# Two-layer decoder with windowed pooling, retention heads and gated embedding projections

A Trainium2 kernel in raw Bass, and a series of changes to it. Each change is traced through the code, then its result is given.

Each of the two layers is a sequence of weight streams: `uq`, `kv` and `gt` for each of four heads, then four `out` and four `pg` streams. In a stream the PE walks 16 slices of 128 rows and accumulates five tiles in `acc`, using three matmuls per slice and tile over high and low parts of activations and weights. ScalarE and VectorE convert operands, empty `acc` as `EMPTIED_BY` assigns, and run small jobs keyed to the slice number; the PE has such jobs too, and most of its results pass through the two alternating `side` banks. Counting semaphores order the engines: `w_lo` and `w_used` for weights, `acc_ready` and `acc_out` for the accumulators, `side_ready` and `side_free` for the side banks, and others for buffers such as `stage`, `Z` and `X`.

## The inputs

The reference program's inputs, by name, type and shape:

~~~text
x_prompt: float32 [1, 512, 2048]
x_sample: float32 [8, 16, 2048]
p_prompt: float32 [2, 1, 512, 256]
p_sample: float32 [2, 8, 16, 256]
state_pool: float32 [2, 8, 15, 1024]
state_ret: float32 [2, 8, 4, 256, 256]
g_mix: float32 [2, 2048]
w_in: float32 [2, 2048, 6144]
w_pool: float32 [2, 4, 256, 256]
pool_scale: float32 [2, 1024]
g_gn: float32 [2, 1024]
w_out: float32 [2, 2048, 2048]
g_ple: float32 [2, 2048]
w_pg: float32 [2, 2048, 2048]
w_ple: float32 [2, 256, 2048]
g_final: float32 [2048]
~~~

## The kernel

This version passes the check below. Parts that the changes do not touch are left out, as marked.

~~~python
from contextlib import ExitStack
import concourse.bass as bass
from concourse import mybir
F32 = mybir.dt.float32
F32R = mybir.dt.float32r
ALU = mybir.AluOpType
ACT = mybir.ActivationFunctionType
P = 128
D = 2048
DEPTH = 2
NPT = 4
NP = NPT * P
NT = NPT + 1
TOK = NT * P
SB, SL = 8, 16
HEADS = 4
DH = 256
HIST = 15
WINDOWS = (2, 4, 8, 16)
PAST = 128
PLE = 256
NW = 512
KT = D // P
PAIRS = KT // 2
EPS, GN_EPS = 1e-6, 1e-5
RET0 = HEADS * DH
G_OUT = D // NW
KINDS = ("uq", "kv", "gt") * HEADS + ("out",) * G_OUT + ("pg",) * G_OUT
G_LAYER = len(KINDS)
SEGMENTS = {"uq": slice(0, 3, 2), "kv": slice(3, 5), "gt": slice(1, 6, 4)}
Q_OUT, Q_PG = HEADS * 3, HEADS * 3 + G_OUT
K_PLAIN = tuple(range(KT))
K_OUT = (0, 1, 2, 3, 4, 5, 8, 9, 10, 11, 12, 13, 6, 7, 14, 15)
K_PG = (0, 1, 2, 3, 4, 5, 8, 9, 10, 11, 6, 7, 12, 13, 14, 15)
ORDERS = (K_PG, K_OUT, K_PG)
def order_of(q):
    n = q % G_LAYER
    return K_PG if n == 0 or n >= Q_PG else K_OUT if n >= Q_OUT else K_PLAIN
EMPTIED_BY = {"uq": "VVAAA", "kv": "AAAAA", "gt": "VVVVA", "out": "VVVVV", "pg": "VVVVA"}
# ... lines 40 to 67 left out
EMPTIED = emptied()
UNIT = side_units()
def ready(*key):
    return UNIT[key] + 1
def freed(*key):
    return UNIT[key] + 3
def count(q, t):
    return EMPTIED[q, t][1]
TAIL = 16
C_MASKP, C_MASKS, C_BANDS, C_HISTS = (i * P for i in range(4))
C_INV = 4 * P
C_D = C_INV + TAIL
C_D2 = C_D + NT
C_VP = C_D2 + NT
C_GP, C_GS = C_VP + 1, C_VP + 2
C_KS = C_GS + 1
C_HEAD = C_KS + 1
PC = (0, KT, 2 * KT)
PC_LAYER = 3 * KT
PC_FIN = DEPTH * PC_LAYER
STREAMS = (0, 4, 2, 6, 1, 5, 3, 7)
BLOCK = 2 * SL
STACK = 3 * SL
STACK_BASE = 64
X_GROUPS = ((0, 2), (2, 4), (4, 8), (8, 12), (12, 16))
H_NEW = 2 * (G_OUT - 1) + NT
UPOOL = 16 * (SB + 1)
def build(nc, a):
    with ExitStack() as ctx:
        def sb(name, shape, dt=F32):
            return ctx.enter_context(nc.sbuf_tensor(name, shape, dt))
        def shared(first, second):
            with nc.sbuf_tensor(*first) as one_tensor:
                pass
            return one_tensor, sb(*second)
        def psum(name, shape):
            return ctx.enter_context(nc.psum_tensor(name, shape, F32))
        def sem(name):
            return ctx.enter_context(nc.semaphore(name))
        HT = sb("HT", [P, KT, NP])
        HS = sb("HS", [P, D])
# ... lines 109 to 113 left out
        Z = sb("Z", [P, NT, NW])
        qT, pT_hi = shared(("qT", [P, 2, TOK], F32), ("pT_hi", [P, 2, TOK], F32R))
        kT, pT_lo = shared(("kT", [P, 2, TOK], F32), ("pT_lo", [P, 2, TOK], F32R))
        ST = sb("ST", [P, NT, P])
        Sp = sb("Sp", [P, 2, DH])
        vd = sb("vd", [P, 2, DH])
        XF, X = shared(("XF", [P, 4, NW], F32), ("X", [P, 4, NW], F32R))
# ... lines 121 to 156 left out
        def o_tokens(h):
            return HT[:, HEADS * 2 + 2 * h:HEADS * 2 + 2 * h + 2].rearrange("p a n -> p (a n)") \
                .rearrange("p (t c) -> p t c", t=NPT)
# ... lines 160 to 162 left out
        kv_parts = nc.dram_tensor("kv_parts", [P, 3, NW], F32, kind="Internal").ap()
        hresT = nc.dram_tensor("h_residual_t", [P, KT, NP], F32, kind="Internal").ap()
        hresS = nc.dram_tensor("h_residual_s", [P, D], F32, kind="Internal").ap()
# ... lines 166 to 204 left out
        def settle(e):
            e.sem_inc(settled, 1)
        def load_x(e, c):
            k = slice(*X_GROUPS[c])
            e.dma_start(HT[:, k], a["x_t"][:, k, 0:NP]).then_inc(x_in[c], 16)
            e.dma_start(xs[:, k], a["x_t"][:, k, NP:TOK]).then_inc(x_in[c], 16)
        def x_group(k):
            return next(c for c, (first, end) in enumerate(X_GROUPS) if first <= k < end)
# ... lines 213 to 242 left out
        def _(po):
# ... lines 244 to 252 left out
            def rsqrt(n):
                po.wait_ge(ms_done, n)
                settle(po)
                nc.gpsimd.tensor_tensor(rstd[:], ms[:], mhalf[:], ALU.pow).then_inc(rstd_done, 1)
            for l in range(DEPTH):
# ... lines 258 to 286 left out
                    def store_state(b):
                        po.wait_ge(side_free, freed("ds", l, h, b))
                        settle(po)
                        po.dma_start(nst_v[l, STREAMS[b], h], Ss[:, b % 4]).then_inc(s_out[b % 4], 16)
# ... lines 291 to 315 left out
                for g in range(G_OUT):
# ... lines 317 to 321 left out
                    k = slice(4 * g, 4 * g + 4)
                    po.dma_start(Z[:, 0:NPT], hresT[:, k] if l else a["x_t"][:, k, 0:NP]).then_inc(res_in, 16)
                    po.dma_start(Z[:, NPT], (hresS if l else xs_v)[:, g * NW:(g + 1) * NW]).then_inc(res_in, 16)
                for j in range(2):
# ... lines 326 to 347 left out
        def _(ac):
            def load_table(n, func):
                ac.wait_ge(tables, n)
                nc.scalar.activation(primer[:], primer[:], func).then_inc(tables, 1)
# ... lines 352 to 362 left out
            def conv_hi(c, i):
# ... lines 364 to 369 left out
                else:
                    last_q = l * G_LAYER + (0, Q_OUT, Q_PG)[part] - 1
                    ac.wait_ge(w_used, last_q * PAIRS + order_of(last_q).index(k) // 2 + 3)
                    if part == 0:
# ... lines 374 to 381 left out
            def t_hi(l, part, j):
# ... lines 383 to 388 left out
                last.then_inc(t_high, 1)
            def stream(q, jobs=lambda s: None):
                for s in range(KT):
                    if s % 2 == 0:
                        hi(q * PAIRS + s // 2 + 1)
                    jobs(s)
            def square(nn, k):
                j = nn * KT + k
                if k >= 2:
                    ac.wait_ge(sq_added, j - 1)
                nc.scalar.activation(stage[:, k % 2], HT[:, k], ACT.Square).then_inc(sq_done, 1)
            def square_sample(nn, g):
                ac.wait_ge(sq_added, nn * KT + 4 * g + 3)
                nc.scalar.activation(stage[:, 0], HS[:, g * NW:(g + 1) * NW], ACT.Square, accum_out=ssq[:, g:g + 1]) \
                    .then_inc(ssq_done, 1)
            def squares(nn, g, s, first):
# ... lines 405 to 410 left out
            def wait_acc(q, t):
                if t < NPT:
                    ac.wait_ge(acc_ready, q * NPT + t + 1)
                else:
                    ac.wait_ge(w_used, q * PAIRS + PAIRS + 2)
            def empty(q, t, out, func=ACT.Copy, scale=1.0):
                wait_acc(q, t)
                nc.scalar.activation(out, acc[:, t], func, scale=scale).then_inc(acc_out["A"], 1)
# ... lines 419 to 422 left out
            for l in range(DEPTH):
# ... lines 424 to 434 left out
                def kv_and_gates(h, extra=lambda s: None):
# ... lines 436 to 442 left out
                    def kv_jobs(s):
# ... lines 444 to 449 left out
                        if s == 14:
                            spread_q(1)
                    stream(q, kv_jobs)
                    ac.wait_ge(pooled, hh + 1)
                    ac.wait_ge(q_rot, hh + 1)
# ... lines 455 to 458 left out
                    def decayed_chunk(c):
                        if c >= 2:
                            ac.wait_ge(side_ready, ready("d", l, h, c - 2))
                        nc.scalar.activation(vd[:, c % 2], Z[:, c, DH:NW], ACT.Copy,
                                             scale=head[:, C_VP:C_VP + 1]).then_inc(vd_in, 1)
                    def split_kv():
                        ac.wait_ge(rot_done, hh * (NT + 1) + NT + 1)
                        if hh:
                            ac.wait_ge(hs_mix, hh)
                        nc.scalar.activation(kv_hi[:, 0:DH], Z[:, NPT, 0:DH], ACT.Copy, scale=head[:, C_KS:C_KS + 1])
                        nc.scalar.activation(kv_hi[:, DH:NW], Z[:, NPT, DH:NW], ACT.Copy).then_inc(kv_split, 1)
                    def write_kv():
                        ac.wait_ge(kv_split, hh * 2 + 2)
                        if hh:
                            ac.wait_ge(kv_stacked, hh * 32)
                        k, v = slice(0, DH), slice(DH, NW)
                        for dst, part, cols in ((slice(0, 2), 0, k), (slice(0, 3, 2), 0, v),
                                                (slice(1, 2), 1, v), (slice(2, 3), 1, k)):
                            n = len(range(*dst.indices(3)))
                            ac.dma_start(kv_parts[:, dst, cols],
                                         stage[:, part, cols].unsqueeze(1).to_broadcast([P, n, DH])) \
                                .then_inc(kv_written, 16)
                    def stack_kv():
                        ac.wait_ge(kv_written, hh * 64 + 64)
                        for i in range(2):
                            ac.dma_start(X[i * STACK_BASE:i * STACK_BASE + STACK].bitcast(F32),
                                         kv_parts[i * (P // 2):(i + 1) * (P // 2)]
                                         .rearrange("(b j) i c -> (j i) b c", j=SL)).then_inc(kv_stacked, 16)
                    def gate_jobs(s):
                        if s == 0:
                            ac.wait_ge(head_in, hh * 48 + 48)
                            ac.wait_ge(acc_out["A"], count(q, NPT))
                        for c in {0: (0, 1), 8: (2,), 11: (3,)}.get(s, ()):
                            decayed_chunk(c)
                        if s in (3, 4, 6):
                            {3: split_kv, 4: write_kv, 6: stack_kv}[s]()
                        extra(s)
                    stream(q + 1, gate_jobs)
                    for t in range(NPT):
                        ac.wait_ge(acc_out["V"], count(q + 1, t))
                        nc.scalar.activation(Z[:, t], Z[:, t], ACT.Silu).then_inc(silu_done, 1)
                    empty(q + 1, NPT, stage[:, 0], ACT.Silu, rstd[:, NPT:NT])
                def first_jobs(s):
                    if l == 0:
                        if s + 3 < KT:
                            conv_hi(0, s + 3)
                        if s == 8:
# ... lines 506 to 519 left out
                    else:
# ... lines 521 to 524 left out
                        if s == 4:
                            ac.wait_ge(gated, l * G_OUT * NT)
                        squares(2 * l, G_OUT - 1, s, 4)
                        if s == 15:
                            load_table(2 * l + 1, ACT.Silu)
                stream(l * G_LAYER, first_jobs)
                ac.wait_ge(rstd_done, 2 * l + 1)
                heads_uq(0)
                for h in range(HEADS - 1):
                    kv_and_gates(h)
                    stream(l * G_LAYER + 3 * h + 3)
                    heads_uq(h + 1)
                def last_gate_jobs(s):
# ... lines 538 to 553 left out
                def later_out_jobs(s, g):
# ... lines 555 to 558 left out
                    if g == G_OUT - 1:
# ... lines 560 to 563 left out
                        if s == 13:
                            t_hi(l, 2, 0)
                stream(l * G_LAYER + Q_OUT, out_jobs)
                for g in range(1, G_OUT):
                    stream(l * G_LAYER + Q_OUT + g, lambda s: later_out_jobs(s, g))
                def split_wple(g):
                    ac.wait_ge(wple_in, (l * G_OUT + g + 1) * 16)
# ... lines 571 to 575 left out
                def pg_jobs(s):
# ... lines 577 to 580 left out
                    if s == 3:
                        ac.wait_ge(acc_out["V"], count(l * G_LAYER + Q_PG - 1, NPT))
                    squares(2 * l + 1, G_OUT - 1, s, 3)
                    if s == 8:
                        split_wple(0)
                    if s == 15:
                        load_table(2 * l + 2, ACT.Sigmoid)
                def later_pg_jobs(s, g):
                    if s == 0:
                        split_wple(g)
                    if s == 4:
                        ac.wait_ge(h_new, H_NEW * l + 2 * g)
                        ac.wait_ge(gated, (l * G_OUT + g) * NT)
                    squares(2 * l + 2, g - 1, s, 4)
                    if g == G_OUT - 1 and l + 1 < DEPTH:
                        if 2 <= s < 14:
                            conv_hi(3 * l + 3, s - 2)
                        if s == 13:
                            t_hi(l + 1, 0, 0)
                def gates(g):
                    q, n = l * G_LAYER + Q_PG + g, (l * G_OUT + g) * NT
                    for t in range(NPT):
                        ac.wait_ge(acc_out["V"], count(q, t))
                        nc.scalar.activation(stage[:, t % 2], stage[:, t % 2], ACT.Sigmoid).then_inc(sig_done, 1)
                    ac.wait_ge(gated, n + 3)
                    empty(q, NPT, stage[:, 0], ACT.Sigmoid, rstd[:, NPT:NT])
                stream(l * G_LAYER + Q_PG, pg_jobs)
                ac.wait_ge(rstd_done, 2 * l + 2)
                gates(0)
                for g in range(1, G_OUT):
                    stream(l * G_LAYER + Q_PG + g, lambda s: later_pg_jobs(s, g))
                    gates(g)
            for t in range(NPT):
                ac.wait_ge(h_new, H_NEW * (DEPTH - 1) + 6 + t + 1)
                nc.scalar.activation(last_sq[t], HT[:, 12 + t], ACT.Square).then_inc(sq_done, 1)
            ac.wait_ge(h_new, H_NEW * DEPTH)
            nc.scalar.activation(vd[:].rearrange("p a b -> p (a b)"), HS[:, D - NW:D], ACT.Square,
# ... lines 618 to 622 left out
        def _(ve):
# ... lines 624 to 627 left out
                def __init__(self, s):
                    self.s, self.n = s, 0
                def __call__(self, ins):
                    ins.then_inc(self.s, 1)
                    self.n += 1
                def wait(self):
                    ve.wait_ge(self.s, self.n)
# ... lines 635 to 642 left out
            def residue(out, whole, k, col, lead):
                return nc.vector.scalar_tensor_tensor(out=out, in0=whole, scalar=par[:, col + k:col + k + 1],
                                                      in1=lead.bitcast(F32), op0=ALU.mult, op1=ALU.subtract)
            def conv_lo(c, i):
# ... lines 647 to 649 left out
                if c == 0:
                    residue(Alo[:, k, NP:TOK], xs[:, k], k, col, Ahi[:, k, NP:TOK])
                residue(Alo[:, k, 0:NP], HT[:, k], k, col, Ahi[:, k, 0:NP]).then_inc(a_lo, 1)
            def t_lo(l, part, j):
                ve.wait_ge(t_high, (3 * l + part - 1) * 4 + j + 1)
# ... lines 655 to 658 left out
                last.then_inc(side_free, 1)
            def stream(q, jobs=lambda s: None):
                for s in range(KT):
                    if s % 2 == 0:
                        lo(q * PAIRS + s // 2 + 1)
                    jobs(s)
            def evac(key, write):
                ve.wait_ge(side_ready, ready(*key))
                write(side[:, UNIT[key] % 2]).then_inc(side_free, 1)
            def copy(dst):
                return lambda bank: nc.vector.tensor_copy(
                    dst, bank[:, 0:dst.free_size()] if len(dst.shape) == 2 else
                    bank[:, 0:dst.free_size()].rearrange("p (a b) -> p a b", a=dst.shape[1]))
            def add_square(nn, k):
                j = nn * KT + k
                ve.wait_ge(sq_done, j + 1)
                if k == 0:
                    nc.vector.tensor_copy(sqacc, stage[:, 0]).then_inc(sq_added, 1)
                else:
                    ve.wait_ge(sq_added, j)
                    nc.vector.tensor_tensor(sqacc, sqacc, stage[:, k % 2], ALU.add).then_inc(sq_added, 1)
            def mean_square(nn):
                evac(("sum", nn), copy(msum[:, 0:NPT]))
# ... lines 682 to 695 left out
            def rstd_rows(nn):
                evac(("row", nn), copy(rstd_row[:]))
                ve.wait_ge(side_free, freed("row", nn))
            def rotate(n, t, off, q):
# ... lines 700 to 709 left out
                nc.vector.tensor_tensor(z[:, 1], tA[:, 1], tB[:, 0], ALU.add).then_inc(rot_done, 1)
            def scaled(q, t, out):
                ve.wait_ge(acc_ready, q * NPT + t + 1)
                nc.vector.tensor_tensor(out, acc[:, t], rstd_row[:], ALU.mult).then_inc(acc_out["V"], 1)
# ... lines 714 to 717 left out
            for l in range(DEPTH):
# ... lines 719 to 743 left out
                def heads_uq(h):
                    q = l * G_LAYER + 3 * h
                    for t in range(2):
                        scaled(q, t, Z[:, t])
# ... lines 748 to 757 left out
                if l == 0:
                    ve.wait_ge(rope_in, 16)
                def kv_and_gates(h, extra=lambda s: None):
                    hh, q = l * HEADS + h, l * G_LAYER + 3 * h + 1
                    out_cols = slice(RET0 + h * DH, RET0 + (h + 1) * DH)
# ... lines 763 to 821 left out
                    def normalize(t, bank):
                        gn(nc.vector.bn_stats(st6[:, t], bank[:, 0:DH]))
                        return nc.vector.tensor_copy(oT[:, t] if t < NPT else HS[:, out_cols], bank[:, 0:DH])
                    def aggregate(t):
                        gn.wait()
                        settle(ve)
                        gn(nc.vector.bn_aggr(mv[:, t], st6[:, t]))
                    def output(c):
                        evac(("o", l, h, c), lambda bank: normalize(c, bank))
                        aggregate(c)
# ... lines 832 to 857 left out
                    def gate_jobs(s):
                        for t in {0: (0, 1), 1: (2, 3), 2: (4,)}.get(s, ()):
                            rotate(hh * (NT + 1) + 1 + t, t, 0, q)
                        if s == 3:
                            evac(("k", l, h, 0), copy(kT[:, 0, 0:NP]))
                            evac(("k", l, h, 1), copy(kT[:, 1, 0:NP]))
                        if s == 4:
                            evac(("k", l, h, 2), copy(kT[:, :, NP:TOK]))
                            ve.wait_ge(kv_split, hh * 2 + 1)
                            nc.vector.scalar_tensor_tensor(
                                out=kv_lo[:, 0:DH], in0=Z[:, NPT, 0:DH], scalar=head[:, C_KS:C_KS + 1],
                                in1=kv_hi[:, 0:DH].bitcast(F32), op0=ALU.mult, op1=ALU.subtract)
                            nc.vector.tensor_tensor(kv_lo[:, DH:NW], Z[:, NPT, DH:NW],
                                                    kv_hi[:, DH:NW].bitcast(F32), ALU.subtract).then_inc(kv_split, 1)
                        if s == 5:
                            evac(("sc", l, h, 0), lambda bank: nc.vector.tensor_tensor(
                                ST[:, 0:NPT], bank.rearrange("p (c n) -> p c n", c=NPT),
                                head[:, C_MASKP:C_MASKP + P].unsqueeze(1).to_broadcast([P, NPT, P]), ALU.mult))
                        if s == 6:
                            evac(("sc", l, h, 1), lambda bank: nc.vector.tensor_tensor(
                                ST[:, NPT], bank[:, 0:P], head[:, C_MASKS:C_MASKS + P], ALU.mult))
                            output(0)
                        if s == 7:
                            update(0)
                        for b in {8: (0, 1), 9: (2, 3)}.get(s, ()):
                            update_stream(b)
                        if s == 10:
                            output(1)
                            update(1)
                        if s == 11:
                            output(2)
                        if s == 12:
                            update(2)
                        if s == 13:
                            output(3)
                            update(3)
                            ve.wait_ge(os_ready, hh + 1)
                            normalize(NPT, osb).then_inc(os_free, 1)
                            aggregate(NPT)
                        if s == 14:
                            row_variance()
                        for b in {12: (4,), 13: (5,), 14: (6, 7)}.get(s, ()):
                            update_stream(b)
                        if s == 15:
                            finish_norm()
                        extra(s)
                    stream(q + 1, gate_jobs)
                    for t in range(NPT):
                        scaled(q + 1, t, Z[:, t])
                    for i in range(2):
                        ve.wait_ge(silu_done, hh * NPT + i + 1)
# ... lines 909 to 911 left out
                    ve.wait_ge(acc_out["A"], count(q + 1, NPT))
                    nc.vector.tensor_tensor(both, both, stage[:, 0].rearrange("p (a b) -> p a b", a=2), ALU.mult) \
                        .then_inc(hs_mix, 1)
                for h in range(HEADS - 1):
                    kv_and_gates(h)
                    stream(l * G_LAYER + 3 * h + 3, lambda s: turned_output(h, s))
                    heads_uq(h + 1)
                def last_gate_jobs(s):
# ... lines 920 to 945 left out
                def later_out_jobs(s, g):
# ... lines 947 to 950 left out
                    if g == G_OUT - 1:
# ... lines 952 to 955 left out
                        if s == 13:
                            t_lo(l, 2, 0)
                stream(l * G_LAYER + Q_OUT, out_jobs)
                add_residual(0)
                for g in range(1, G_OUT):
                    stream(l * G_LAYER + Q_OUT + g, lambda s: later_out_jobs(s, g))
                    add_residual(g)
                def ple(g, i):
                    evac(("ple", l, g, i), copy(Z[:, i]))
                def split_wple(g):
                    ve.wait_ge(wple_high, l * G_OUT + g + 1)
                    nc.vector.tensor_tensor(wple_lo, wple, wple_hi.bitcast(F32), ALU.subtract).then_inc(wple_low, 1)
                def gate_ple(g):
                    q, n = l * G_LAYER + Q_PG + g, l * G_OUT + g
                    ve.wait_ge(side_free, freed("ple", l, g, NT - 1))
                    def gated_tile(t):
                        if t < NPT:
                            ve.wait_ge(sig_done, n * NPT + t + 1)
                        else:
                            ve.wait_ge(acc_out["A"], count(q, NPT))
                        nc.vector.tensor_tensor(Z[:, t], stage[:, t % 2], Z[:, t], ALU.mult).then_inc(gated, 1)
                    if g:
                        ve.wait_ge(ssq_done, (2 * l + 2) * G_OUT + g)
                    else:
                        ve.wait_ge(ssq_done, (2 * l + 2) * G_OUT)
                    scaled(q, 0, stage[:, 0])
                    scaled(q, 1, stage[:, 1])
                    for t in range(2):
                        gated_tile(t)
                        ve.wait_ge(gated, n * NT + t + 1)
                        scaled(q, t + 2, stage[:, t])
                    for t in (2, 3, 4):
                        gated_tile(t)
                def add_ple(g):
                    ve.wait_ge(gated, (l * G_OUT + g + 1) * NT)
                    tiles, cols = HT[:, 4 * g:4 * g + 4], HS[:, g * NW:(g + 1) * NW]
                    nc.vector.tensor_tensor(tiles, tiles, Z[:, 0:NPT], ALU.add).then_inc(h_new, 1)
                    nc.vector.tensor_tensor(cols, cols, Z[:, NPT], ALU.add).then_inc(h_new, 1)
                def pg_jobs(s):
                    if s < 4:
                        conv_lo(3 * l + 2, 12 + s)
                    for j in {0: (1,), 2: (2,), 5: (3,)}.get(s, ()):
                        t_lo(l, 2, j)
                    if 3 <= s < 7:
                        add_square(2 * l + 1, 9 + s)
                    if s == 8:
                        split_wple(0)
                        mean_square(2 * l + 1)
                    if s == 9:
                        ple(0, 0)
                        diagonals(2 * l + 1)
                    if s == 10:
                        rstd_rows(2 * l + 1)
                    if 11 <= s <= 14:
                        ple(0, s - 10)
                def later_pg_jobs(s, g):
                    if s == 0:
                        split_wple(g)
                    if s == 1:
                        add_ple(g - 1)
                    if s == 3:
                        ve.wait_ge(h_new, H_NEW * l + 2 * g)
                    if s % 2 and 3 <= s <= 11:
                        ple(g, s // 2 - 1)
                    if 4 <= s < 8:
                        add_square(2 * l + 2, 4 * (g - 1) + s - 4)
                    if g == G_OUT - 1 and l + 1 < DEPTH:
                        if 2 <= s < 14:
                            conv_lo(3 * l + 3, s - 2)
                        if s == 13:
                            t_lo(l + 1, 0, 0)
                stream(l * G_LAYER + Q_PG, pg_jobs)
                gate_ple(0)
                for g in range(1, G_OUT):
                    stream(l * G_LAYER + Q_PG + g, lambda s: later_pg_jobs(s, g))
                    gate_ple(g)
                for t in range(NT):
                    ve.wait_ge(gated, ((l + 1) * G_OUT - 1) * NT + t + 1)
                    out = HT[:, 12 + t] if t < NPT else HS[:, D - NW:D]
                    nc.vector.tensor_tensor(out, out, Z[:, t], ALU.add).then_inc(h_new, 1)
# ... lines 1036 to 1047 left out
        def _(pe):
            pe.sem_inc(w_used, 2)
            def mm(out, lhsT, rhs, start=True, stop=True):
                return nc.tensor.matmul(out, lhsT, rhs, start=start, stop=stop)
            def stream(q, jobs=lambda s: None, first_of=None, by_tiles=False):
                ks, flipped = order_of(q), KINDS[q % G_LAYER] != "kv"
                def tile(s, t):
                    k = ks[s]
                    p, kk = divmod(s, 2)
                    if s == 0 and q:
                        e, n = EMPTIED[q - 1, t]
                        pe.wait_ge(acc_out[e], n)
                    if first_of and t == 0:
                        pe.wait_ge(a_lo, (first_of[0] * 3 + first_of[1]) * KT + s + 1)
                    if first_of and first_of != (0, 0) and t == NPT and s % 4 == 0:
                        pe.wait_ge(side_free, freed("s", *first_of, s // 4))
                    hi, lo = Whi[:, p % 2, kk], Wlo[:, p % 2, kk]
                    first, last = s == 0, s == KT - 1
                    if flipped and t < NPT:
                        cols = slice(t * P, (t + 1) * P)
                        mm(acc[:, t], hi[:, cols], Ahi[:, k, 0:NP], first, False)
                        mm(acc[:, t], lo[:, cols], Ahi[:, k, 0:NP], False, False)
                        done = mm(acc[:, t], hi[:, cols], Alo[:, k, 0:NP], False, last)
                    else:
                        tok = slice(t * P, (t + 1) * P)
                        mm(acc[:, t], Ahi[:, k, tok], hi, first, False)
                        mm(acc[:, t], Ahi[:, k, tok], lo, False, False)
                        done = mm(acc[:, t], Alo[:, k, tok], hi, False, last)
                    if kk == 1 and t == NT - 1:
                        done.then_inc(w_used, 1)
                    elif last:
                        done.then_inc(acc_ready, 1)
                for s in range(KT - (2 if by_tiles else 0)):
                    if s % 2 == 0:
                        pe.wait_ge(w_lo, q * PAIRS + (s // 2 + 3))
                    for t in range(NT):
                        tile(s, t)
                    jobs(s)
                if by_tiles:
                    pe.wait_ge(w_lo, q * PAIRS + PAIRS + 2)
                    for t in range(NT):
                        tile(KT - 2, t)
                        tile(KT - 1, t)
            def unit(*key):
                pe.wait_ge(side_free, UNIT[key] + 1)
                return side[:, UNIT[key] % 2]
            def turn_sample(l, part, j):
                bank = unit("s", l, part, j)
                for i, k in enumerate(ORDERS[part][4 * j:4 * j + 4]):
                    last = nc.tensor.transpose(bank[:, i * P:(i + 1) * P], HS[:, k * P:(k + 1) * P], ident[:])
                last.then_inc(side_ready, 1)
            def sums(nn):
                last_norm = nn == 2 * DEPTH
                pe.wait_ge(sq_added, nn * KT + (12 if last_norm else KT))
                if nn == 0:
                    pe.wait_ge(zeroed, 3)
                if last_norm:
                    pe.wait_ge(sq_done, nn * KT + KT)
                bank = unit("sum", nn)
                parts = (sqacc, *last_sq) if last_norm else (sqacc,)
                for t in range(NPT):
                    for i, part in enumerate(parts):
                        last = mm(bank[:, t:t + 1], part[:, t * P:(t + 1) * P], ones[:, 0:1],
                                  i == 0, i == len(parts) - 1)
                last.then_inc(side_ready, 1)
            def rows(nn):
                bank = unit("row", nn)
                pe.wait_ge(diag_done, nn + 1)
                mm(bank, ones[:], diag.rearrange("p t n -> p (t n)")).then_inc(side_ready, 1)
            for l in range(DEPTH):
                def first_jobs(s):
                    if l:
                        for j in {0: (1,), 2: (2,), 5: (3,)}.get(s, ()):
                            if j == 3:
                                pe.wait_ge(h_new, H_NEW * l)
                            turn_sample(l, 0, j)
                    if s == 12:
                        sums(2 * l)
                    if s == 14:
                        rows(2 * l)
                def turn_output(h, s):
                    if s == 2:
                        pe.wait_ge(o_norm, l * HEADS + h + 1)
                        oT = o_tokens(h)
                        for i in range(2):
# ... lines 1133 to 1136 left out
                            last.then_inc(side_ready, 1)
                stream(l * G_LAYER, first_jobs, first_of=(l, 0))
                def kv_and_gates(h, extra=lambda s: None):
                    hh, q = l * HEADS + h, l * G_LAYER + 3 * h + 1
                    def band():
# ... lines 1142 to 1162 left out
                    def kv_jobs(s):
# ... lines 1164 to 1174 left out
                        if s == 8:
                            pe.wait_ge(rot_done, hh * (NT + 1) + 1)
                            turn_queries()
                    stream(q, kv_jobs)
                    def turn_keys(i):
                        bank = unit("k", l, h, i)
# ... lines 1181 to 1220 left out
                    def stream_update(b):
# ... lines 1222 to 1224 left out
                        s = STREAMS[b]
                        block_rows = slice(s // 4 * STACK_BASE, s // 4 * STACK_BASE + STACK)
                        kv = X[block_rows, s % 4]
                        for half in range(2):
                            last = mm(bank[:, half * DH:(half + 1) * DH], kv[:, half * P:(half + 1) * P], kv[:, DH:NW])
                        last.then_inc(side_ready, 1)
                    def gate_jobs(s):
                        if s == 3:
                            pe.wait_ge(rot_done, hh * (NT + 1) + NT + 1)
                            turn_keys(0)
                            turn_keys(1)
                        if s == 4:
                            turn_keys(2)
                        if s == 5:
                            pe.wait_ge(q_rot, hh + 1)
                            pe.wait_ge(side_free, freed("k", l, h, 1))
                            scores(0, range(NPT))
                        if s == 6:
                            pe.wait_ge(side_free, freed("k", l, h, 2))
                            scores(1, (NPT,))
                            pe.wait_ge(side_free, freed("sc", l, h, 0))
                            output(0)
                        if s == 7:
                            update(0)
                            pe.wait_ge(side_free, freed("sc", l, h, 1))
                            pe.wait_ge(qtm_in, hh * 2 + 2)
                            if hh:
                                pe.wait_ge(os_free, hh)
                            mm(osb[:, 0:DH], ST[:, NPT], Z[:, NPT, DH:NW], stop=False)
                            stream_outputs(0)
                        for b in {8: (0, 1), 9: (2, 3)}.get(s, ()):
                            stream_update(b)
                        if s == 10:
                            output(1)
                            update(1)
                        if s == 11:
                            output(2)
                        if s == 12:
                            update(2)
                            stream_outputs(1)
                            stream_update(4)
                        if s == 13:
                            output(3)
                            update(3)
                        for b in {13: (5,), 14: (6, 7)}.get(s, ()):
                            stream_update(b)
                        extra(s)
                    stream(q + 1, gate_jobs)
                for h in range(HEADS - 1):
                    kv_and_gates(h)
                    stream(l * G_LAYER + 3 * h + 3, lambda s: turn_output(h, s))
                def last_gate_jobs(s):
                    if s == 15:
                        turn_sample(l, 1, 0)
                kv_and_gates(HEADS - 1, last_gate_jobs)
                def out_jobs(s):
                    for j in {0: (1,), 4: (2,), 9: (3,)}.get(s, ()):
                        if j == 3:
                            pe.wait_ge(hs_mix, (l + 1) * HEADS)
                        turn_sample(l, 1, j)
                    turn_output(HEADS - 1, s)
                stream(l * G_LAYER + Q_OUT, out_jobs, first_of=(l, 1))
                for g in range(1, G_OUT - 1):
                    stream(l * G_LAYER + Q_OUT + g)
                def last_out_jobs(s):
                    if s == 13:
                        turn_sample(l, 2, 0)
                stream(l * G_LAYER + Q_PG - 1, last_out_jobs)
                def ple(g, i):
                    bank = unit("ple", l, g, i)
# ... lines 1295 to 1306 left out
                def pg_jobs(s):
                    for j in {0: (1,), 2: (2,), 5: (3,)}.get(s, ()):
                        if j == 3:
                            pe.wait_ge(acc_out["V"], count(l * G_LAYER + Q_PG - 1, NPT))
                        turn_sample(l, 2, j)
                    if s == 8:
                        sums(2 * l + 1)
                    if s == 9:
                        pe.wait_ge(wple_low, l * G_OUT + 1)
                        ple(0, 0)
                    if s == 10:
                        rows(2 * l + 1)
                    if 11 <= s <= 14:
                        ple(0, s - 10)
                stream(l * G_LAYER + Q_PG, pg_jobs, first_of=(l, 2))
                def later_pg_jobs(s, g):
                    if s == 3:
                        pe.wait_ge(wple_low, l * G_OUT + g + 1)
                    if s % 2 and 3 <= s <= 11:
                        ple(g, s // 2 - 1)
                    if g == G_OUT - 1 and l + 1 < DEPTH and s == 13:
                        turn_sample(l + 1, 0, 0)
                for g in range(1, G_OUT):
                    stream(l * G_LAYER + Q_PG + g, lambda s: later_pg_jobs(s, g), by_tiles=(g == G_OUT - 1))
            sums(2 * DEPTH)
            rows(2 * DEPTH)
_INS = ["x_sample", "state_pool", "state_ret", "w_in", "w_pool", "w_out", "w_pg", "w_ple", "g_final"]
_OUTS = [("y_prompt_t", (P, KT, NP)), ("y_sample", (SB, SL, D)),
         ("new_pool_prompt_t", (DEPTH, HEADS, P, 2, HIST)), ("new_ret_prompt", (DEPTH, 1, HEADS, DH, DH)),
         ("new_pool_sample", (DEPTH, SB, HIST, HEADS * DH)), ("new_ret_sample", (DEPTH, SB, HEADS, DH, DH))]
def _tables():
    import numpy as np
    n = np.arange(P)
    pos = np.concatenate([np.arange(NP), PAST + np.arange(P) % SL]).astype(np.float32)
    half = DH // 2
    inv = np.float32(1.0) / (np.float32(10000.0) ** (np.arange(half, dtype=np.float32) / np.float32(half)))
    ang = (pos[:, None] * inv[None, :].astype(np.float32)).astype(np.float32).astype(np.float64)
    rope = np.concatenate([np.cos(ang), np.sin(ang)], axis=1).reshape(NT, P, DH).transpose(1, 0, 2)
    cs = np.stack([np.cos(ang[0:NP]).T, np.sin(ang[0:NP]).T], axis=1)
    head = np.zeros((HEADS, P, C_HEAD))
    b, i = n // SL, n % SL
    same = b[:, None] == b[None, :]
    key_scale = DH ** -0.5
    for h in range(HEADS):
        g = 1.0 - 2.0 ** (-5.0 - h)
# ... lines 1352 to 1358 left out
        t[:, C_GP], t[:, C_GS] = g ** P, g ** SL
        t[:, C_KS] = g ** (SL - 1.0 - i) * key_scale
        w = WINDOWS[h]
        t[:, C_INV:C_INV + TAIL] = 1.0 / np.minimum(w, np.arange(TAIL) + 1.0)[None, :]
        inside = (n[:, None] <= n[None, :]) & (n[:, None] > n[None, :] - w)
        t[:, C_BANDS:C_BANDS + P] = (same & inside) / w - np.eye(P)
        r = np.arange(SB * HIST)
        t[0:SB * HIST, C_HISTS:C_HISTS + P] = ((r // HIST)[:, None] == b[None, :]) & \
            ((r % HIST - HIST)[:, None] > i[None, :] - w)
        t[0:SB * HIST, C_HISTS:C_HISTS + P] /= w
    return {"c_ident": np.eye(P, dtype=np.float32), "c_rope": rope.astype(np.float32), "c_cs": cs.astype(np.float32),
            "c_head": head.astype(np.float32)}
def _layouts(inputs):
    import numpy as np
    def columns(prompt, sample):
        rows = np.concatenate([np.asarray(prompt)[..., 0, :, :],
                               np.asarray(sample).reshape(*sample.shape[:-3], SB * SL, sample.shape[-1])], axis=-2)
        parts = rows.reshape(*rows.shape[:-1], rows.shape[-1] // P, P)
        return np.moveaxis(parts, (-1, -2), (0, -2))
    def scales(*names):
        return np.concatenate([np.asarray(inputs[n]) for n in names], axis=-1).reshape(-1, KT, P)
    x_t = columns(inputs["x_prompt"], inputs["x_sample"])
    p_t = columns(inputs["p_prompt"], inputs["p_sample"])
    layers = np.stack([scales("g_mix"), scales("pool_scale", "g_gn"), scales("g_ple")], axis=1)
    par = np.concatenate([layers.reshape(DEPTH * 3 * KT, P), np.asarray(inputs["g_final"]).reshape(KT, P)], axis=0).T
    return {"x_t": x_t, "p_t": p_t, "c_par": par}
def kernel(**inputs):
    import numpy as _np
    import concourse.bacc as _bacc
    from concourse import mybir as _mybir
    from concourse.bass_utils import run_bass_kernel_spmd as _run
    nc = _bacc.Bacc("TRN2", target_bir_lowering=False, num_devices=1)
    arrays, a = {}, {}
    for name, value in [(n, inputs[n]) for n in _INS] + list(_layouts(inputs).items()) + list(_tables().items()):
        value = _np.ascontiguousarray(value)
        arrays[f"in_{name}"] = value
        a[name] = nc.dram_tensor(f"in_{name}", value.shape, _mybir.dt.from_np(value.dtype), kind="ExternalInput").ap()
    for name, shape in _OUTS:
        a[name] = nc.dram_tensor(f"out_{name}", shape, F32, kind="ExternalOutput").ap()
    build(nc, a)
    r = _run(nc, [arrays], core_ids=[0])
    out = {name: r.results[0][f"out_{name}"] for name, _ in _OUTS}
    out["y_prompt_t"] = out["y_prompt_t"].transpose(2, 1, 0).reshape(1, NP, D)
# ... lines 1402 to 1404 left out
~~~

## The check

Each version is built for the chip and then run in the instruction-level simulator with its race detector on. The run must end, and the outputs must be finite and agree with the reference within bounds. A version can fail by a data race (a PSUM bank conflict among them), a semaphore race, a deadlock, NaN or inf, wrong values, a read of memory that it has not written, or a refusal by the build. The simulator fills memory that was never written with NaN and refuses most reads of bytes that still belong to an earlier tile.

## Change 1, to the kernel above

~~~diff
--- before.py
+++ after.py
@@ -1077,7 +1077,7 @@
                         done.then_inc(w_used, 1)
                     elif last:
                         done.then_inc(acc_ready, 1)
-                for s in range(KT - (2 if by_tiles else 0)):
+                for s in range(KT - 2):
                     if s % 2 == 0:
                         pe.wait_ge(w_lo, q * PAIRS + (s // 2 + 3))
                     for t in range(NT):
~~~

The slice loop of the PE's `stream` now stops at `KT - 2` for every stream, while the tail under `if by_tiles:` is unchanged. Two things are to be checked: whether every stream still multiplies its last two slices and brings `acc_ready` and `w_used` to the counts waited for, and whether every PE job keyed to `s == 14` or `s == 15` is still issued.

In `tile`, `last = s == KT - 1` holds only at s = 15, and `done.then_inc(acc_ready, 1)` sits behind it. The loop now ends at s = 13 and stream 0 has no `by_tiles` tail. Its slices 14 and 15 are never multiplied, it adds 0 to `acc_ready` instead of 4, and `w_used` gains 7 (odd s from 1 to 13) instead of 8.

`jobs(s)` also stops at 13. `first_jobs` issues `sums(2 * l)` at `s == 12`, but `rows(2 * l)` at `s == 14` is skipped. The side unit `("row", 0)` is never filled, and the `evac(("row", nn), ...)` in VectorE's `rstd_rows` waits on `side_ready` for it.

The circle closes in stream 1. At s = 0 the PE waits for `acc_out["V"]` from `EMPTIED[0, 0]`. `"uq": "VVAAA"` gives tile 0 to VectorE, whose `scaled(q, t, Z[:, t])` needs `acc_ready` at 1, while ScalarE's tile 2 needs 3. The count is 0, and any further increment is queued behind the PE's own wait. The three engines hold each other: deadlock.

Verdict: it deadlocks.

Result: the version deadlocked.

~~~text
DeadlockException: Deadlock detected!
simulate(): machine quiescent with 44 timeline(s) still parked — deadlock:
  core 0 I-1062: parked on SemWait { wait: SyncWait { sync_type: semaphore, id: 120, ant_name: Some("acc_out_v"), wait_mode: sem_ge_imm, wait_value: Some(2), wait_reg: None }, receive_overhead_ns: 8 }
  core 0 I-1865: parked on SemWait { wait: SyncWait { sync_type: semaphore, id: 118, ant_name: Some("acc_ready"), wait_mode: sem_ge_imm, wait_value: Some(3), wait_reg: None }, receive_overhead_ns: 8 }
  core 0 I-1867: parked on DeviceAcquire { device: Engine { engine: Activation, component: WAIT_STAGE }, role: OTHER, parts: DeviceParts { mask: 65535, mode: 0 } }
  core 0 I-1869: parked on DeviceAcquire { device: Engine { engine: Activation, component: WAIT_STAGE }, role: OTHER, parts: DeviceParts { mask: 65535, mode: 0 } }
[cut]
~~~

## Change 2, to the kernel above

~~~diff
--- before.py
+++ after.py
@@ -1327,7 +1327,7 @@
                     if g == G_OUT - 1 and l + 1 < DEPTH and s == 13:
                         turn_sample(l + 1, 0, 0)
                 for g in range(1, G_OUT):
-                    stream(l * G_LAYER + Q_PG + g, lambda s: later_pg_jobs(s, g), by_tiles=(g == G_OUT - 1))
+                    stream(l * G_LAYER + Q_PG + g, lambda s: later_pg_jobs(s, g))
             sums(2 * DEPTH)
             rows(2 * DEPTH)
 _INS = ["x_sample", "state_pool", "state_ret", "w_in", "w_pool", "w_out", "w_pg", "w_ple", "g_final"]
~~~

The last `pg` stream of each layer drops `by_tiles`, so its final two slices run slice by slice across the tiles like the others. Two things are to be checked: whether `acc_ready` and `w_used` still reach the counts their waiters expect with each tile's sum complete, and whether `later_pg_jobs`, now also called at `s` 14 and 15, leaves the order of `side` units intact.

Without `by_tiles` the loop covers s = 0 to 15. Its wait at s = 14 is `q * PAIRS + (s // 2 + 3)`, or 8q + 10, equal to the tail's `q * PAIRS + PAIRS + 2`. Every tile still takes slice 14 and then 15 into `acc[:, t]`, with stop at 15. Tiles 0 to 3 each add 1 to `acc_ready` there, and tile 4 adds 1 to `w_used` at each odd s, 8 in all. With the initial 2, that meets ScalarE's wait for 8q + 10.

The Trainium skill's TensorE page states that matmuls complete in program order. When tile t signals, slices 0 to 14 of all tiles and slice 15 of tiles 0 to t are done, which contains all that preceded that signal tile by tile. No waiter is released before work it relied on, and `tile` adds no wait at s = 14 or 15.

The PE's `later_pg_jobs` acts at `s == 3`, at odd s from 3 to 11, and at `s == 13`. At 14 and 15 every condition is false, so no `unit` call is added or moved and the side order stands.

Verdict: it passes the check.

Result: the version passed the check.

## Change 3, to the kernel above

~~~diff
--- before.py
+++ after.py
@@ -481,7 +481,7 @@
                     def stack_kv():
                         ac.wait_ge(kv_written, hh * 64 + 64)
                         for i in range(2):
-                            ac.dma_start(X[i * STACK_BASE:i * STACK_BASE + STACK].bitcast(F32),
+                            ac.dma_start(XF[i * STACK_BASE:i * STACK_BASE + STACK],
                                          kv_parts[i * (P // 2):(i + 1) * (P // 2)]
                                          .rearrange("(b j) i c -> (j i) b c", j=SL)).then_inc(kv_stacked, 16)
                     def gate_jobs(s):
@@ -980,10 +980,10 @@
                         ve.wait_ge(ssq_done, (2 * l + 2) * G_OUT)
                     scaled(q, 0, stage[:, 0])
                     scaled(q, 1, stage[:, 1])
-                    for t in range(2):
-                        gated_tile(t)
-                        ve.wait_ge(gated, n * NT + t + 1)
-                        scaled(q, t + 2, stage[:, t])
+                    gated_tile(0)
+                    scaled(q, 2, stage[:, 0])
+                    gated_tile(1)
+                    scaled(q, 3, stage[:, 1])
                     for t in (2, 3, 4):
                         gated_tile(t)
                 def add_ple(g):
~~~

`stack_kv` now names its DMA destination through `XF` instead of a bitcast of `X`, and `gate_ple` unrolls its two-step loop without the waits on `gated`. Two things are to be checked: whether each `scaled` write into `stage[:, t]` stays ordered after the read by `gated_tile(t)`, and whether `XF` covers the bytes that `stream_update` reads through `X`.

`gated_tile(0)` reads `stage[:, 0]` and `scaled(q, 2, stage[:, 0])` overwrites it, both on VectorE. The wait inside `scaled` is on `acc_ready`, which the PE raises; the removed `ve.wait_ge(gated, n * NT + t + 1)` was what tied the write to the completed read. Only queue position orders the pair now. That weakness is reached late: `gate_ple` first runs after stream `Q_PG`, number 16.

`shared` opens `XF` in a `with` whose body is `pass`, so `XF` is released before `X` is allocated and takes over its bytes, 4 × 512 × 4 = 8,192 per partition. `stack_kv` runs at s = 6 of stream 2 and now fills rows 0 to 47 and 64 to 111 under the name `XF`. From s = 8 of that stream, `stream_update(0)` reads `kv = X[block_rows, s % 4]`: rows 0 to 47, slot 0.

Those bytes belong to the earlier tensor `XF`, so the simulator refuses the matmul's read of `X`, fourteen streams before `gate_ple`. A chip would find the same float32 bits at the same place; for this read only the simulator's rule is broken.

Verdict: it reads memory that it has not written, or goes out of bounds.

Result: the version read memory that it had not written, or went out of bounds.

~~~text
RuntimeError: Attempt to read data for sbuf tensor X (id: 22) accessed memory that's potentially conflicting with
  - XF (line 100, 
~~~
